# A change to a kernel

A Trainium2 kernel in Tile. Each change is traced through the code before it is run; then its result is given, and at the end why.

## The inputs

From the reference program:

~~~python
D_MODEL = 2048
BATCH = 1
SEQ = 256
DEPTH = 2
N_MIXERS = 2
N_LAYERS_A = (DEPTH + N_MIXERS - 1) // N_MIXERS
N_LAYERS_B = DEPTH // N_MIXERS
CHUNK = 64
EPS = 1e-6
A_HEADS = 8
A_DV = D_MODEL // A_HEADS
A_DK = A_DV // 2
A_QK = A_HEADS * A_DK
A_V = A_HEADS * A_DV
A_IN = 2 * A_QK + 2 * A_V + 4 * A_HEADS
B_EXPAND = 128
B_HEADS = D_MODEL // B_EXPAND
B_DK = B_EXPAND
B_DV = D_MODEL // B_HEADS
B_F = B_HEADS * B_DK
B_V = B_HEADS * B_DV
B_IN = 3 * B_F + 2 * B_V
D_FF = 5504
CONV_W = 3
kernel_name = "hybrid_mlstm_hgrn2_convglu_encoder"
_drawn_inputs = setup_inputs
def setup_inputs(seed: int = 0) -> dict:
    key = jax.random.key(seed)
    ks = jax.random.split(key, 20)
    f32 = jnp.float32
    nrm = lambda k, shape, scale: jax.random.normal(k, shape, f32) * scale
    i_bias = -3.0 + 0.1 * jax.random.normal(ks[0], (N_LAYERS_A, 2, A_HEADS), f32)
    f_bias = jnp.linspace(3.0, 6.0, A_HEADS, dtype=f32) + 0.1 * jax.random.normal(ks[1], (N_LAYERS_A, 2, A_HEADS), f32)
    b_gate = jnp.stack([i_bias[:, 0], f_bias[:, 0], i_bias[:, 1], f_bias[:, 1]], axis=1).reshape(N_LAYERS_A, 4 * A_HEADS)
    return {
        "x": jax.random.normal(ks[2], (BATCH, SEQ, D_MODEL), f32),
        "norm_mix_g": 1.0 + nrm(ks[3], (DEPTH, D_MODEL), 0.02),
        "norm_ffn_g": 1.0 + nrm(ks[4], (DEPTH, D_MODEL), 0.02),
        "mlstm_w_in": nrm(ks[5], (N_LAYERS_A, D_MODEL, A_IN), D_MODEL ** -0.5),
        "mlstm_b_gate": b_gate,
        "mlstm_head_g": 1.0 + nrm(ks[6], (N_LAYERS_A, A_V), 0.02),
        "mlstm_w_out": nrm(ks[7], (N_LAYERS_A, A_V, D_MODEL), A_V ** -0.5),
        "hgrn_w_in": nrm(ks[8], (N_LAYERS_B, D_MODEL, B_IN), D_MODEL ** -0.5),
        "hgrn_lb": nrm(ks[9], (DEPTH, B_F), 0.5),
        "hgrn_head_g": 1.0 + nrm(ks[10], (N_LAYERS_B, B_V), 0.02),
        "hgrn_w_out": nrm(ks[11], (N_LAYERS_B, B_V, D_MODEL), B_V ** -0.5),
        "ffn_w_up": nrm(ks[12], (DEPTH, D_MODEL, 2 * D_FF), D_MODEL ** -0.5),
        "ffn_conv_w": nrm(ks[13], (DEPTH, CONV_W, D_FF), CONV_W ** -0.5),
        "ffn_conv_b": nrm(ks[14], (DEPTH, D_FF), 0.02),
        "ffn_w_down": nrm(ks[15], (DEPTH, D_FF, D_MODEL), D_FF ** -0.5),
        "final_g": 1.0 + nrm(ks[16], (D_MODEL,), 0.02),
    }
def setup_inputs(seed=0):
    import zlib
    import numpy as np
    out = dict(_drawn_inputs(seed))
    spreads = {}
    factors = {'mlstm_head_g': 3.77,
     'hgrn_head_g': 21.318,
     'ffn_conv_b': 3.556,
     'final_g': 8.444,
     'norm_ffn_g': 3.522}
    for name, (base, spread) in spreads.items():
        noise = np.random.default_rng([zlib.crc32(name.encode()), seed]).standard_normal(out[name].shape)
        drawn = base * np.exp(spread * noise) if base else spread * noise
        out[name] = __import__('jax').numpy.asarray(drawn.astype(out[name].dtype))
    for name, factor in factors.items():
        out[name] = (out[name] * factor).astype(out[name].dtype)
    return out
~~~

## The kernel

This version passes the check below. Parts that the changes do not touch are left out, as marked.

~~~python
from contextlib import ExitStack
import numpy as np
import concourse.bass as bass
import concourse.tile as tile
from concourse import mybir
F32 = mybir.dt.float32
F32R = mybir.dt.float32r
I32 = mybir.dt.int32
AF = mybir.ActivationFunctionType
ALU = mybir.AluOpType
PSUM = bass.MemoryType.PSUM
P = 128
T = 256
D = 2048
KT = D // P
FT = 5504 // P
FA = 22
FB = FT - FA
AH = 8
BH = 16
EPS = 1e-6
QSCALE = 128 ** -0.5
BIG = 1.0e4
NEG = -3.0e38
_COLS = [
# ... lines 26 to 32 left out
NPP = _n
STEP = 1.9
SPREAD = 2.4
LOOK = 3
RAW = 3
WB = 4
MORE = 2
MIX = 5
LEAD = 48
TEMP = 3
GATES = 4 * AH
SEVEN = (range(10), range(1, 9)), (range(10), range(1, 8))
FLY = (), (5,), (), ()
FIRST = 7
SPLIT = (0, 1, 6), (0, 1, 6)
END = 3
SCRATCH = 4096
SEVEN_MIX = (2, 4, 6)
QUAD = 32
TMS = (0, 4, 8, 11, 15, 18, 21)
LEVELS = (1, 2, 4, 8, 16, 32, 64)
FINE = 5
C_ID, C_MF, C_MB, C_SUM, C_LV = 0, 128, 384, 640, 768
MASKS = C_LV - C_MF
NCST = C_LV + FINE * QUAD
def trunk_kernel(ctx, tc, xT, x_d, fg_d, pp_d, cst_d, w_gate, w_first, w_aq, w_ak, w_av, w_ao, w_aout, w_ao2,
# ... lines 59 to 61 left out
    keep = ctx.enter_context(tc.tile_pool(name="keep", bufs=1))
    wpool = ctx.enter_context(tc.tile_pool(name="wpool", bufs=1))
    ev = ctx.enter_context(tc.tile_pool(name="ev", bufs=1))
    psm = ctx.enter_context(tc.tile_pool(name="psm", bufs=4, space=PSUM))
    psa = ctx.enter_context(tc.tile_pool(name="psa", bufs=4, space=PSUM))
    pp = keep.tile([P, NPP], F32, name="pp")
    ident = keep.tile([P, P + 32], F32, name="ident")[:, 0:P]
    ones = keep.tile([P, P], F32, name="ones")
    pad = keep.tile([P, 8], F32, name="pad")
    hmx = keep.tile([P, 2], F32, name="mhalf")
    hm = keep.tile([P, 2, D], F32, name="hm")
    def col(name, i):
        o = OFF[name] + i
        return pp[:, o:o + 1]
    def aux(name):
        return psa.tile([P, 512], F32, tag="aux", name=name)
    class Side:
        def __init__(self):
            self.now, self.jobs = 0.0, []
        def push(self, gen):
            self.jobs.append([gen, self.now])
        def step(self, job):
            try:
                job[1] = self.now + (next(job[0]) or STEP)
            except StopIteration:
                self.jobs.remove(job)
        def tick(self, dt):
            self.now += dt
            for job in list(self.jobs):
                if job[1] <= self.now:
                    self.step(job)
        def until(self, ready):
            while not ready():
                assert self.jobs
                for job in list(self.jobs):
                    self.step(job)
        def drain(self):
            self.until(lambda: not self.jobs)
    side, held = Side(), []
    class Chunk:
        def __init__(self, kind, src, nk, x, done, before=None, last=False, swap=(), first=False, paced=False, fixed=False):
            self.last, self.swap, self.first, self.paced, self.fixed = last, swap, first, paced, fixed
            self.kind, self.src, self.nk, self.x, self.done, self.before = kind, src, nk, x, done, before
            self.width = {"fm": 256, "tm": 512, "st": 512}[kind]
    pin = tc.keep_in_program_order
    turns = dict(w=0, t=0)
    def load_raw(src, b0, b1, start=nc.sync.dma_start):
        raw = wpool.tile([P, 2048], F32, tag="raw", bufs=RAW, name="raw")
        start(raw[:, :b1 - b0], src[:, b0:b1])
        return raw
    def split_weights(chunks):
        def parts(r, m, pin=lambda ins: ins, more=None):
            where, bufs = wpool, WB
            if more is not None:
                turns["w"] += 1
                if turns["w"] % 3 == 0:
                    where, bufs = more, MORE
            wh, wl = (where.tile([P, 1024], F32R, tag=n, bufs=bufs, name=n) for n in ("wh", "wl"))
            pin(act.copy(wh[:, :m], r))
            pin(dve.tensor_tensor(wl[:, :m], r, wh[:, :m].bitcast(F32), ALU.subtract))
            return wh, wl
# ... lines 123 to 153 left out
    def temporary(pool_, name):
        ff = pool_.name == "ff"
        return pool_.tile([P, 1536], F32, tag="avc" if ff else name, bufs=TEMP if ff else 2, name=name)
    def split_squares(ch, parts):
        units, raws, kept = (ch.nk + 1) // 2, {}, {}
        side.until(lambda: all(ch.waits))
        def raw(u):
            if u not in raws and u < units:
                n = 1536 if u in ch.stored else min(2048, 1024 * ch.nk - 2048 * u)
                raws[u] = load_raw(ch.src, 2048 * u, 2048 * u + n)
                if u in ch.stored:
                    kept[u] = temporary(ch.pool, "T")
                    nc.sync.dma_start(kept[u], ch.stored[u][:, 0:1536])
                    nc.sync.dma_start(raws[u][:, 1536:2048], ch.stored[u][:, 1536:2048])
            return raws.get(u)
        def combine(u):
            r, T = raw(u), temporary(ch.pool, "T")
            B11, B22, B21, B12 = (r[:, j * 512:(j + 1) * 512] for j in range(4))
            T2, T3, T4 = (T[:, j * 512:(j + 1) * 512] for j in range(3))
            for x, y, out in ((B12, B22, T3), (B12, B11, B12), (B22, B12, T2), (B21, T2, T4)):
                dve.tensor_tensor(out, x, y, ALU.subtract)
            kept[u] = T
        for u in range(units):
            r = raw(u)
            hold = pin if u - 1 in ch.seven and u not in ch.seven else lambda ins: ins
            yield *parts(r[:, 0:1024], 1024, hold, ch.pool), 1
            if u + 1 in ch.seven and u + 1 not in ch.stored:
                combine(u + 1)
            if u in ch.seven:
                yield *parts(kept[u][:, 0:1024], 1024, more=ch.pool), 1
            if 2 * u + 1 < ch.nk:
                yield *parts(r[:, 1024:2048], 1024, hold, ch.pool), 1
            if u in ch.seven:
                yield *parts(kept[u][:, 1024:1536], 512, more=ch.pool), 1
    def banks():
        return [psm.tile([P, 512], F32, tag="mm", name="mm") for _ in range(2)]
    def squares_by_seven(ch, fetch, ready):
        P1, P6, P7, P5 = psm_ = banks() + banks()
        C11, C12, C21, C22 = psa_ = [aux("pc") for _ in range(4)]
        begun = set()
        held.append(ch)
        def product(ps, x, w, stop, pin=lambda ins: ins, bank=None):
            (xh, xl), (wh, wl) = x, w
            bank = bank or id(ps)
            for i, (a, b) in enumerate(((xh, wh), (xh, wl), (xl, wh))):
                pin(pe.matmul(ps, a, b, start=bank not in begun, stop=stop and i == 2))
                begun.add(bank)
        def half(x, t):
            return x[:, t * P:(t + 1) * P], x[:, T + t * P:T + (t + 1) * P]
        def block(p, i):
            return tuple(w[:, i * 512:(i + 1) * 512] for w in p)
        def ending(u0):
            while len(ready) < ch.nk - 2 * u0:
                fetch()
            for t in range(2):
                c, todo, left = (C11, C12, C21, C22)[2 * t:2 * t + 2], [], iter(ready)
                for k in range(2 * u0, ch.nk, 2):
                    p, x0 = next(left)[:2], half(ch.x(k), t)
                    todo += [(0, x0, block(p, 0))]
                    if k + 1 == ch.nk:
                        todo += [(1, x0, block(p, 1))]
                        break
                    q, x1 = next(left)[:2], half(ch.x(k + 1), t)
                    todo += [(1, x1, block(p, 1)), (0, x1, block(q, 0)), (1, x0, block(q, 1))]
                if t:
                    todo.sort(key=lambda o: o[0])
                end = [max(i for i, o in enumerate(todo) if o[0] == j) for j in range(2)]
                tail = [o for o in todo if o[0]] if t else []
                for i, (j, x, w) in enumerate(todo[:len(todo) - len(tail)]):
                    product(c[j], x, w, i == end[j], pin)
                if t:
                    rest, n = psm.tile([P, 512], F32, tag="mm", name="rest"), len(tail) - 1
                    for i, (_, x, w) in enumerate(tail):
                        product(c[1][:, 0:256], x, [v[:, 0:256] for v in w], i == n, pin, id(c[1]))
                    for i, (_, x, w) in enumerate(tail):
                        product(rest[:, 0:256], x, [v[:, 256:512] for v in w], i == n, pin, id(rest))
                    c = (*c, rest)
                ch.half(c, t)
        units, last = (ch.nk + 1) // 2, max(ch.seven)
        alone = max(set(range(units)) - set(ch.seven))
        for u in range(units):
            if ch.last and u == units - END:
                ending(u)
                held.pop()
                return
            fetch()
            p = ready.pop(0)
            end = u == units - 1
            if 2 * u + 1 == ch.nk:
                x = ch.x(2 * u)
                for ps, t, w in ((C11, 0, 0), (C12, 0, 1), (C21, 1, 0), (C22, 1, 1)):
                    product(ps, half(x, t), block(p[:2], w), True)
                side.tick(2.7)
# ... lines 247 to 249 left out
            def products(*them):
                for ps, x, w in them:
                    product(ps, x, w, u == last if ps in psm_ else end)
                    side.tick(0.65)
            def piece():
                fetch()
                q = ready.pop(0)[:2]
                return block(q, 0), block(q, 1)
            B11, B22 = block(p[:2], 0), block(p[:2], 1)
            if u in ch.seven:
                S1, S3, S2, S4 = ch.sums(u)
                products((P1, A11, B11))
                if not end:
                    products((C12, S4, B22))
                T2, T3 = piece()
                products((P6, S2, T2), (P7, S3, T3))
                B21, T1 = piece()
                if not end:
                    products((C11, A12, B21))
                products((P5, S1, T1))
                T4, _ = piece()
                if not end:
                    products((C21, A22, T4))
                if u == last:
# ... lines 274 to 279 left out
            for ps, (x, w), (y, v) in ((C11, (A11, B11), (A12, B21)), (C12, (A11, B12), (A12, B22)),
                                       (C21, (A21, B11), (A22, B21)), (C22, (A21, B12), (A22, B22))):
                product(ps, x, w, False)
                product(ps, y, v, end or ps is C22 and u == alone)
                side.tick(1.3)
        held.pop()
        ch.done(psa_)
    def stream(chunks):
        pieces = split_weights(chunks)
        ready = []
        def fetch():
            p = next(pieces, None)
            if p is not None:
                ready.append(p)
        for _ in range(LOOK):
            fetch()
        for ch in chunks:
# ... lines 297 to 303 left out
            while k < ch.nk:
                fetch()
                wh, wl, n = ready.pop(0)
                if ch.kind == "fm":
                    ops = [(kk, f, part) for kk in range(n) for f in range(2) for part in "hl"]
                    for i in ch.swap:
                        i -= 2 * k
                        if 0 <= i < 2 * n - 1:
                            ops[2 * i + 1:2 * i + 3] = ops[2 * i + 2], ops[2 * i + 1]
                    hold = pin if ch.fixed else lambda ins: ins
                    for kk, f, part in ops:
                        x = ch.x(k + kk)
                        c = kk * ch.width + f * P
                        if part == "h":
                            hold(pe.matmul(ps[f], wh[:, c:c + P], x, start=k + kk == 0, stop=False))
                            continue
# ... lines 320 to 337 left out
    def split(dst, src, gcol, pin=lambda ins: ins):
        pin(act.activation(dst[:, 0:T], src, AF.Copy, scale=gcol))
        pin(dve.scalar_tensor_tensor(dst[:, T:2 * T], src, gcol, dst[:, 0:T].bitcast(F32), ALU.mult, ALU.subtract))
    def fm_sum(mp, ps, dst):
        b = mp.tile([P, T], F32, tag="b", bufs=3, name="b")
        act.copy(b, ps[:, T:2 * T])
        dve.tensor_tensor(dst, ps[:, 0:T], b, ALU.add)
    def fm_scaled(mp, ps, R, dst, scale=None):
        fm_sum(mp, ps, dst)
        if scale is None:
            dve.tensor_tensor(dst, dst, R, ALU.mult)
        else:
            dve.scalar_tensor_tensor(dst, dst, scale, R, ALU.mult, ALU.mult)
    def late(dst, src):
        tc.keep_in_program_order(nc.sync.dma_start(dst, src))
    def aside(dst, src):
        tc.keep_in_program_order(pool.dma_start(dst, src))
    class Norm:
        def __init__(self, gname, goff):
            self.g, self.o = gname, goff
            self.xs, self.rc_, self.R_ = [None] * KT, None, None
        def take(self, k, src, g=None, *pin):
            self.xs[k] = keep.tile([P, 2 * T], F32R, tag=f"xt{k}", name=f"xt{k}")
            split(self.xs[k], src, col(self.g, self.o + k) if g is None else g, *pin)
        def squares(self, c, pin=lambda ins: ins):
            if c == 0:
                self.ss = ev.tile([P, 2, 4], F32, tag="ss8", bufs=2, name="ss8")
            cs = slice(512 * c, 512 * c + 512)
            for t in range(2):
                square(hm[:, t, cs], self.ss[:, t, c:c + 1], pin)
        def total(self, pin=lambda ins: ins):
            ss = self.ss
            pin(dve.tensor_tensor(ss[:, :, 0:2], ss[:, :, 0:2], ss[:, :, 2:4], ALU.add))
            pin(dve.tensor_tensor(ss[:, :, 0:1], ss[:, :, 0:1], ss[:, :, 1:2], ALU.add))
        def add(self, c):
            self.squares(c)
            side.push(self.turn(c))
        def turn(self, c):
            yield 2.5
            while held and not held[-1].rest:
                yield 1.0
            for k0 in (4 * c, 4 * c + 2):
                pz = psm.tile([P, 512], F32, tag="mm", name="pz") if held else aux("pz")
# ... lines 381 to 391 left out
        def finish(self):
            sums = [self.ss[:, t, 0:1] for t in range(2)]
            rc = ev.tile([P, 2], F32, tag="rc", bufs=2, name="rc")
            for t in range(2):
                dve.tensor_scalar(rc[:, t:t + 1], sums[t], 1.0 / D, EPS, ALU.mult, ALU.add)
            pool.tensor_tensor(rc, rc, hmx, ALU.pow)
            self.rc_ = rc
        def spread(self):
            dg = ev.tile([P, T], F32, tag="dg", bufs=1, name="dg")
            for t in range(2):
                dve.tensor_scalar(dg[:, t * P:(t + 1) * P], ident, self.rc_[:, t:t + 1], None, ALU.mult)
            pr = aux("pr")
            for t in range(2):
                pe.matmul(pr[:, t * P:(t + 1) * P], ones[:, 0:P], dg[:, t * P:(t + 1) * P], start=True, stop=True)
            self.R_ = ev.tile([P, T], F32, tag="R", bufs=1, name="R")
            act.copy(self.R_, pr[:, 0:T])
        @property
        def R(self):
            side.until(lambda: self.R_ is not None)
            return self.R_
        @property
        def rc(self):
            side.until(lambda: self.rc_ is not None)
            return self.rc_
        def x(self, k):
            side.until(lambda: self.xs[k] is not None)
            return self.xs[k]
    class FinalNorm:
        def begin(self, mp):
            small = mp.tile([P, 64], F32, name="fss")
            self.ss = small[:, 0:8].rearrange("p (a b) -> p a b", a=2)
            self.rc = small[:, 8:10]
        def load(self):
            self.g = [keep.tile([P, 512], F32, tag=f"xt{c}", name=f"fg{c}") for c in range(4)]
            for c in range(4):
                pool.dma_start(self.g[c], fg_d[:, c * 512:(c + 1) * 512].broadcast_to([P, 512]))
        def add(self, c):
            cs = slice(512 * c, 512 * c + 512)
            for t in range(2):
                square(hm[:, t, cs], self.ss[:, t, c:c + 1])
            side.push(self.scale(c))
        def scale(self, c):
            cs = slice(512 * c, 512 * c + 512)
            yield 3.0
            for t in range(2):
                dve.tensor_tensor(hm[:, t, cs], hm[:, t, cs], self.g[c], ALU.mult)
                yield 2.0
            if c == 1:
                ss = self.ss
                dve.tensor_tensor(ss[:, :, 0:1], ss[:, :, 0:1], ss[:, :, 1:2], ALU.add)
                dve.tensor_scalar(self.rc, ss[:, :, 0], 1.0 / D, EPS, ALU.mult, ALU.add)
        def half(self, ps, t):
            side.drain()
            ss, rc = self.ss[:, t], self.rc[:, t:t + 1]
            dve.tensor_tensor(hm[:, t, 1024:1536], hm[:, t, 1024:1536], ps[0], ALU.add)
            square(hm[:, t, 1024:1536], ss[:, 2:3])
            dve.tensor_scalar(rc, ss[:, 2:3], 1.0 / D, rc, ALU.mult, ALU.add)
            last = keep.tile([P, 512], F32, tag=f"xt{4 + t}", name="fl")
            h = hm[:, t, 1536:2048]
            dve.tensor_tensor(h, h, ps[1], ALU.add)
            m = 256 if t else 512
            dve.scalar_tensor_tensor(last[:, 0:m], h[:, 0:m], 1.0 / D, h[:, 0:m], ALU.mult, ALU.mult, accum_out=ss[:, 3:4])
            dve.tensor_tensor(rc, rc, ss[:, 3:4], ALU.add)
            if t:
                h = h[:, m:512]
                dve.tensor_tensor(h, h, ps[2][:, 0:m], ALU.add)
                dve.scalar_tensor_tensor(last[:, m:512], h, 1.0 / D, h, ALU.mult, ALU.mult, accum_out=ss[:, 2:3])
                dve.tensor_tensor(rc, rc, ss[:, 2:3], ALU.add)
            pool.tensor_tensor(rc, rc, hmx[:, 0:1], ALU.pow)
            pieces = (0, 512), (1024, 1536), (512, 1024), (1536, 2048)
            if t:
# ... lines 463 to 470 left out
    def square(src, total, pin=lambda ins: ins):
        jk = ev.tile([P, 512], F32, tag="jk", bufs=1, name="jk")
        pin(act.activation(jk, src, AF.Square, accum_out=total))
    def head_scale(ss, width):
        rs = ev.tile([P, 2], F32, tag="rs", bufs=6, name="rs")
        dve.tensor_scalar(rs, ss, 1.0 / width, EPS, ALU.mult, ALU.add)
        pool.tensor_tensor(rs, rs, hmx, ALU.pow)
        return rs
    def project(wsrc, nk, x, norm):
        def done(c):
            def f_(ps):
                for t in range(2):
                    h = hm[:, t, 512 * c:512 * c + 512]
                    dve.tensor_tensor(h, h, ps[t], ALU.add)
                if norm is not None:
                    norm.add(c)
            return f_
        return [Chunk("tm", wsrc(c), nk, x, done(c)) for c in range(4)]
    def slot(j, name, more=None):
        where = keep if j < KT else more
        return where.tile([P, 2 * T], F32R, tag=f"yt{j}", name=f"{name}{j}")
    def token_sums(mp, i, a, b, S, last=None):
        m = 384 if last else 512
        sx = mp.tile([P, 2 * m], F32R, tag=f"sx{i}", name="sx")
        for i, (x, y, op) in enumerate(((a[:, P:T], b[:, P:T], ALU.add), (a[:, P:T], a[:, 0:P], ALU.subtract),
                                        (S[:, 0:P], a[:, 0:P], ALU.subtract), (b[:, 0:P], S[:, 2 * P:3 * P], ALU.subtract))):
            dve.tensor_tensor(S[:, i * P:(i + 1) * P], x, y, op)
        act.copy(sx[:, 0:m], S[:, 0:m])
        dve.tensor_tensor(sx[:, m:2 * m], S[:, 0:m], sx[:, 0:m].bitcast(F32), ALU.subtract)
        if last:
            act.copy(last[0], S[:, m:512])
            dve.tensor_tensor(last[1], S[:, m:512], last[0].bitcast(F32), ALU.subtract)
        return [(sx[:, i * P:(i + 1) * P], sx[:, m + i * P:m + (i + 1) * P]) for i in range(m // P)] + ([last] if last else [])
    def pair(src, nk, c0, x, sums, norm, seven):
        def part(t, c):
            o = 512 * (c0 + c)
            return hm[:, t, o:o + 512]
        def mid(ps):
            P1, P6, P7, P5 = ps
            u = ev.tile([P, 512], F32, tag="jk", bufs=1, name="u")
            pin(act.copy(u, P1))
            pin(dve.tensor_tensor(part(0, 0), part(0, 0), P1, ALU.add))
            dve.tensor_tensor(u, u, P6, ALU.add)
            dve.tensor_tensor(part(0, 1), part(0, 1), P5, ALU.add)
            dve.tensor_tensor(part(0, 1), part(0, 1), u, ALU.add)
            dve.tensor_tensor(part(1, 1), part(1, 1), P5, ALU.add)
            dve.tensor_tensor(u, u, P7, ALU.add)
            pool.tensor_tensor(part(1, 0), part(1, 0), u, ALU.add)
            pool.tensor_tensor(part(1, 1), part(1, 1), u, ALU.add)
        def done(ps):
            for c in range(2):
                for t in range(2):
                    h = part(t, c)
                    dve.tensor_tensor(h, h, ps[2 * t + c], ALU.add)
                if norm is not None and c == 0:
                    norm.add(c0)
            if norm is not None:
                side.push(second())
        def second():
            yield 3.0
            norm.add(c0 + 1)
        ch = Chunk("st", src, nk, x, done)
        ch.mid, ch.seven, ch.sums = mid, seven, sums
        ch.stored, ch.waits, ch.pool, ch.ends, ch.rest = {}, (), None, False, False
        return ch
    def prepare(tiles, todo, first, period, finished, start, ahead):
        loaded = []
        def load(i):
            if i < len(todo):
                r = tiles(i)
                for j in range(2):
                    start(r[j], todo[i][0][:, j * 1024:(j + 1) * 1024])
                loaded.append(r)
# ... lines 544 to 564 left out
    def prepare_early(mp, layer, first, period):
        todo, finished = early[layer]
        side.push(prepare(lambda i: [mp.tile([P, 1024], F32, tag=f"p{j}", name="praw") for j in range(2)],
                          todo, first, period, finished, late, False))
    def store(ch, src, u, todo):
        ch.stored[u] = tscr[turns["t"]]
        turns["t"] += 1
        todo.append((src[:, 2048 * u:2048 * (u + 1)], ch.stored[u]))
    def mixed(w, w2, x, norm, close, layer=None):
        c0, _, _, c3 = project(lambda c: w[c // 3], KT, x, norm)
        op, SX, first = ExitStack(), {}, c0.done
        def sums(u):
            side.until(lambda: u in SX)
            return SX[u]
        two = pair(w2, KT, 1, x, sums, norm, SEVEN_MIX)
        if layer is not None:
            for u in SEVEN_MIX:
                store(two, w2, u, early[layer][0])
            two.waits = [early[layer][1]]
        def token():
            for i, u in enumerate(SEVEN_MIX):
                f = temporary(two.pool, "f")
                for j in range(2):
                    y = x(2 * u + j).bitcast(F32)
                    dve.tensor_tensor(f[:, j * T:(j + 1) * T], y[:, 0:T], y[:, T:2 * T], ALU.add)
                SX[u] = token_sums(two.pool, i, f[:, 0:T], f[:, T:2 * T], f[:, 2 * T:4 * T])
                yield 5.0
        def done(ps):
            side.drain()
            close()
            two.pool = op.enter_context(tc.tile_pool(name="op", bufs=1))
            two.pool.tile([P, LEAD], F32, name="lead")
            first(ps)
            side.push(token())
        c0.done, c3.before = done, op.close
        return [c0, two, c3]
    def mlstm(norm, nxt):
        YT = [None] * KT
        H = 64
        stack, startup = ExitStack(), ExitStack()
        masks = stack.enter_context(tc.tile_pool(name="mk", bufs=1)).tile([P, MASKS], F32, name="masks")
        MF, MB, SUM = (masks[:, o - C_MF:o - C_MF + n] for o, n in ((C_MF, 256), (C_MB, 256), (C_SUM, 128)))
        sp = startup.enter_context(tc.tile_pool(name="sp", bufs=1))
        gx = sp.tile([P, KT + KT * T], F32, name="gx")
        wg = sp.tile([P, KT * GATES], F32, name="wg")
        gw = wg.rearrange("p (k c) -> p k c", k=KT)
        hx = gx[:, KT:].rearrange("p (k t) -> p k t", k=KT)
        box = {}
        def load(loaded, follower):
            raws = [keep.tile([P, 512], F32, tag=f"yt{k}", name=f"raw{k}") for k in range(KT)]
            def w(k):
                pin(nc.sync.dma_start(raws[k], w_first[:, k * 512:(k + 1) * 512]))
            def x(q, a, b):
                q.dma_start(gx[:, a:b], xT[:, a:b])
# ... lines 619 to 627 left out
            for b in (0, 2048):
                r = wpool.tile([P, 2048], F32, tag="raw", bufs=RAW, name="raw")
# ... lines 630 to 639 left out
        def first_x(k, pin=None):
            if pin is not None:
                norm.take(k, hx[:, k], gx[:, k:k + 1], pin)
            return norm.xs[k]
        def begin():
            c = stack.enter_context(tc.tile_pool(name="cols", bufs=1))
            box["cc"] = c.tile([P, 2, H], F32, name="cc")
            box["emn"] = c.tile([P, 2, H], F32, name="emn")
            mp = box["mp"] = stack.enter_context(tc.tile_pool(name="ml", bufs=1))
            box["V"] = [mp.tile([P, 2, 2, 258], F32R, name=name) for name in ("Vh", "Vl")]
            for i, v in enumerate(box["V"]):
                for t in range(2):
                    pool.tensor_copy(v[:, t, :, 256:258], pad[:, 4 * i:4 * i + 4].rearrange("p (a b) -> p a b", a=2))
        def gates(gs):
            with tc.tile_pool(name="gt", bufs=1) as gp:
                R = norm.R
                gz = gp.tile([P, T], F32, name="gz")
# ... lines 657 to 660 left out
                xf = gp.tile([H, T], F32, tag="xf", name="xf")
                e = gp.tile([H, T], F32, name="e")
                u = gp.tile([H, T], F32, tag="u", name="u")
                l = gp.tile([H, T], F32, tag="l", name="l")
                lf = gp.tile([H, T], F32, name="lf")
# ... lines 666 to 675 left out
                B = gp.tile([H, T], F32, tag="l", name="B")
# ... lines 677 to 683 left out
                C = gp.tile([H, T + 2], F32, name="C")
                M = gp.tile([H, T + 2], F32, tag="u", name="M")
                m = gp.tile([H, T], F32, tag="xf", name="m")
# ... lines 687 to 693 left out
                def turn():
                    pt = aux("pt")
                    for t in range(2):
                        pe.transpose(pt[:, t * H:(t + 1) * H], C[:, 1 + t * P:1 + (t + 1) * P], ident[0:H, 0:H])
                        pe.transpose(pt[:, P + t * H:P + (t + 1) * H], m[:, t * P:(t + 1) * P], ident[0:H, 0:H])
                    act.copy(box["cc"], pt[:, 0:P].rearrange("p (a b) -> p a b", a=2))
                    act.activation(box["emn"], pt[:, P:2 * P].rearrange("p (a b) -> p a b", a=2), AF.Exp, scale=-1.0)
# ... lines 701 to 707 left out
        def two_parts(ps, name, scale=None):
            z = box["mp"].tile([P, T], F32, tag="qk", bufs=2, name="qk")
            zs = box["mp"].tile([P, 2 * T], F32R, tag=name, bufs=2, name=name)
            fm_scaled(box["mp"], ps, norm.R, z, scale)
            act.copy(zs[:, 0:T], z)
            dve.tensor_tensor(zs[:, T:2 * T], z, zs[:, 0:T].bitcast(F32), ALU.subtract)
            return zs
        def weights(hd):
            mp, cc = box["mp"], box["cc"]
            Mb = mp.tile([P, 2, T], F32, tag="Mb", bufs=2, name="Mb")
            for dr in range(2):
                r = dr * 32 + hd
                pool.dma_start(Mb[:, dr], mscr[r:r + 1].broadcast_to([P, T]))
            W = mp.tile([P, 768], F32, tag="W", bufs=2, name="W")
            for lo, hi, s, dr, t0, mk in segs:
                cs = cc[:, s, dr * 32 + hd:dr * 32 + hd + 1]
                dve.scalar_tensor_tensor(W[:, lo:hi], Mb[:, dr, t0:t0 + hi - lo], cs, mk, ALU.subtract, ALU.max)
            act.activation(W, W, AF.Exp, scale=-1.0)
            return W
        def head(st, j):
# ... lines 728 to 730 left out
            S = aux("S")
# ... lines 732 to 736 left out
            Wh = mp.tile([P, 768], F32R, tag="Wh", bufs=2, name="Wh")
            Wl = mp.tile([P, 768], F32R, tag="Wl", bufs=2, name="Wl")
# ... lines 739 to 741 left out
            y = mp.tile([P, 2, T], F32, tag="y", bufs=2, name="y")
            for t, dr, terms in ((0, 0, ((0, 0),)), (0, 1, ((384, 0), (512, 1))),
# ... lines 744 to 746 left out
                for i, (w, v) in enumerate(parts):
                    pe.matmul(pn[:, 0:258], w, v, start=(i == 0), stop=(i == len(parts) - 1))
                rd = mp.tile([P, 1], F32, tag="rd", bufs=4, name="rd")
                act.activation(rd, pn[:, 256:257], AF.Abs)
# ... lines 751 to 757 left out
            ss = mp.tile([P, 2], F32, tag="ss", bufs=2, name="ss")
            for t in range(2):
                jk = ev.tile([P, 512], F32, tag="jk", bufs=1, name="jk")
                act.activation(jk[:, 0:T], y[:, t], AF.Square, accum_out=ss[:, t:t + 1])
            st["y"][j] = (y, head_scale(ss, 256))
        def finish(st):
            for j in range(2):
                while st["y"][j] is None:
                    yield
                y, rs = st["y"][j]
                pz = aux("pz")
                for t in range(2):
                    dve.scalar_tensor_tensor(y[:, t], y[:, t], rs[:, t:t + 1], st["sg"][:, t, j * T:(j + 1) * T],
                                             ALU.mult, ALU.mult)
                yield
                for t in range(2):
                    for v in range(2):
                        pe.transpose(pz[:, v * T + t * P:v * T + (t + 1) * P], y[:, t, v * P:(v + 1) * P], ident)
                for v in range(2):
                    i = 2 * (2 * st["pr"] + j) + v
                    YT[i] = slot(i, "ya")
                    split(YT[i], pz[:, v * T:(v + 1) * T], col("a_head_g", i))
                yield
        chunks = []
        for pr in range(AH // 2):
            st = dict(pr=pr, y=[None, None], W=[None, None])
            def done_v(ps, pin=lambda ins: ins, st=st):
                Vh, Vl = box["V"]
                for t in range(2):
                    v, sc = ps[t].rearrange("p (a b) -> p a b", a=2), norm.rc[:, t:t + 1]
                    pin(act.activation(Vh[:, t, :, 0:256], v, AF.Copy, scale=sc))
                    pin(dve.scalar_tensor_tensor(Vl[:, t, :, 0:256], v, sc, Vh[:, t, :, 0:256].bitcast(F32),
                                                 ALU.mult, ALU.subtract))
                st["V"] = (Vh, Vl)
            def done_q(ps, st=st):
                st["q"] = [two_parts(ps[j], "q", QSCALE) for j in range(2)]
                for j in range(2):
                    st["W"][j] = weights(2 * st["pr"] + j)
            def done_k(ps, st=st):
                st["k"] = [two_parts(ps[j], "k") for j in range(2)]
                for j in range(2):
                    side.push(head(st, j))
            def done_o(ps, st=st):
                sg = box["mp"].tile([P, 2, 512], F32, tag="sg", bufs=1, name="sg")
                for t in range(2):
                    act.activation(sg[:, t], ps[t], AF.Sigmoid, scale=norm.rc[:, t:t + 1])
                st["sg"] = sg
                side.push(finish(st))
            def gate():
                pin(dve.tensor_tensor(gw, gw, gx[:, 0:KT].unsqueeze(2).broadcast_to([P, KT, GATES]), ALU.mult))
            def sums():
                for c in range(4):
                    norm.squares(c, pin)
                norm.total(pin)
            def done_first(ps, done_v=done_v):
                pq = aux("pq")
                for k in range(KT):
                    o = k % 4 * GATES
                    pin(pe.matmul(pq[o:o + GATES, 0:T], gw[:, k], hx[:, k], start=k < 4, stop=k >= KT - 4))
                startup.close()
                begin()
                gs = box["mp"].tile([P, 768], F32, tag="W", bufs=2, name="gs")[:, 0:T]
                act.copy(gs, pq[:, 0:T])
                norm.finish()
                done_v(ps, note)
                side.push(start(gs))
                prepare_early(box["mp"], 0, 62.0, 25.0)
            last = {}
            def note(ins):
                last[ins.ins.engine] = ins.ins.name
                return pin(ins)
            def behind_v(ins):
                tc.add_manual_dep(ins.ins, last[ins.ins.engine],
                                  mybir.DependencyInfo(mybir.DependencyClass.NoSync, mybir.DependencyReason.DATA),
                                  reason="order")
                return ins
            def start(gs):
                yield 6.0
                norm.spread()
                yield 1.0
                gates(gs)
            if pr == 0:
                chunks.append(Chunk("tm", w_first, KT, first_x, done_first, first=True))
                chunks[0].load, chunks[0].gate, chunks[0].sums, chunks[0].behind_v = load, gate, sums, behind_v
            else:
                chunks.append(Chunk("tm", w_av[pr - 1], KT, norm.x, done_v, paced=True))
            chunks.append(Chunk("fm", w_aq[pr], KT, norm.x, done_q, swap=((), (2,), (1,), (2,))[pr], paced=pr > 0))
            chunks.append(Chunk("fm", w_ak[pr], KT, norm.x, done_k, paced=pr > 0))
            chunks.append(Chunk("tm", w_ao[pr], KT, norm.x, done_o, paced=pr > 0))
        def yx(k):
            side.until(lambda: YT[k] is not None)
            return YT[k]
        return chunks + mixed(w_aout, w_ao2, yx, nxt, stack.close)
    def hgrn(norm, nxt):
        YT = [None] * KT
        stack = ExitStack()
        box = {}
        def begin():
            mp = box["mp"] = stack.enter_context(tc.tile_pool(name="hg", bufs=1))
            box["lv"] = mp.tile([P, 2 * P], F32, name="lv")
            late(box["lv"][:, 0:FINE * QUAD], cst_d[:, C_LV:])
            prepare_early(mp, 1, 30.0, 38.0)
            box["turn"] = 0
            lb = box["lb"] = mp.tile([P, KT], F32, name="lb")
            oml = box["oml"] = mp.tile([P, KT], F32, name="oml")
            t0 = mp.tile([P, 2, KT], F32, name="t0")
            t1 = mp.tile([P, KT], F32, name="t1")
            raw = pp[:, OFF["lb"]:OFF["lb"] + 2 * KT].rearrange("p (a b) -> p a b", a=2)
            dve.tensor_tensor(t1, raw[:, 0], raw[:, 1], ALU.max)
            for i in range(2):
                dve.tensor_tensor(t0[:, i], raw[:, i], t1, ALU.subtract)
# ... lines 869 to 876 left out
        def blocks(z, h):
            return bass.AP(z.tensor, z.offset, [list(z.ap[0]), [640, 2], [2 * h, T // (2 * h)], [T + h, 2], [1, h]])
        def gview(g, n, h):
            return bass.AP(g.tensor, g.offset + 1, [list(g.ap[0]), [n, 2], [2, n // 2], [n - 1, 2], [0, h]])
        def take(hd, what, ps):
            mp = box["mp"]
            st = heads[hd]
            if what == 0:
                st["q"] = mp.tile([P, T], F32, tag="q", bufs=2, name="q")
                fm_scaled(mp, ps, norm.R, st["q"], box["oml"][:, hd:hd + 1])
                st["QK"] = mp.tile([P, 1280], F32, tag="QK", bufs=2, name="QK")
                st["G"] = mp.tile([P, 768], F32, tag="G0", bufs=2, name="G")
# ... lines 889 to 891 left out
            KZ, QZ, G = st["QK"][:, 0:512], st["QK"][:, 640:1152], st["G"]
            z = mp.tile([P, T], F32, tag="z", bufs=2, name="z")
# ... lines 894 to 902 left out
            else:
                st["ks"] = mp.tile([P, T], F32, tag="ks", bufs=2, name="ks")
                pool.tensor_tensor(st["ks"], KZ[:, 0:T], KZ[:, T:2 * T], ALU.add)
                side.push(head(hd))
        def head(hd):
            mp = box["mp"]
            st = heads[hd]
            while hd and "done" not in heads[hd - 1]:
                yield 0.3
            QK = st["QK"]
            KZ, QZ = QK[:, 0:640], QK[:, 640:1280]
            q, ks, G = st["q"], st["ks"], st["G"]
            AT = mp.tile([P, 4, P], F32, tag="AT", bufs=2, name="AT")
            AD = mp.tile([P, 2, QUAD], F32, tag="AD", bufs=2, name="AD")
            def gather(h):
                i = box["turn"] % (4 + MIX)
                box["turn"] += 1
                if i < 4:
                    m = keep.tile([P, 2, T], F32, tag=f"yt{KT - 4 + i}", name=f"kq{i}")
                else:
                    m = mp.tile([P, 2, T], F32, tag="kq", bufs=MIX, name="kq")
                act.copy(m, blocks(QK, h))
                return m[:, 0], m[:, 1]
            def product(pd, k, q, n, at):
                for b in range(8):
                    o, c, t = b % 4 * QUAD, b // 4 * pd.shape[1] // 2, at(b)
                    c += t % P if pd.shape[1] == T else 0
                    pe.matmul(pd[o:o + QUAD, c:c + n], k[:, b * QUAD:(b + 1) * QUAD], q[:, t:t + n], start=True, stop=True)
            def both(ps):
                return ps.rearrange("p (a b) -> p a b", a=2)
# ... lines 933 to 937 left out
            for li, h in enumerate(LEVELS):
                two, by = blocks(QK, h), gview(G, n, h)
                for j in range(2):
                    dve.tensor_tensor(two[:, j], two[:, j], by[:, j], ALU.mult)
                if h < 64:
                    ms.append(gather(2 * h))
                    n //= 2
                    G2 = mp.tile([P, 3 * n], F32, tag=f"G{h}", bufs=2, name="G2")
                    pool.tensor_tensor(G2, G[:, 0:6 * n:2], G[:, 1:6 * n:2], ALU.mult)
                    G = G2
# ... lines 948 to 972 left out
            y = mp.tile([P, T], F32, tag="y", bufs=4, name="y")
            ss = mp.tile([P, 2], F32, tag="ss", bufs=2, name="ss")
# ... lines 975 to 979 left out
            for t in range(2):
                jk = ev.tile([P, 512], F32, tag="jk", bufs=1, name="jk")
                act.activation(jk[:, 0:P], y[:, t * P:(t + 1) * P], AF.Square, accum_out=ss[:, t:t + 1])
            st["y"] = (y, head_scale(ss, 128))
        def finish(qd, four):
            for j in range(4):
                hd = 4 * qd + j
                while "y" not in heads[hd]:
                    yield
                y, rs = heads[hd]["y"]
                for t in range(2):
                    c = slice(t * P, (t + 1) * P)
                    dve.scalar_tensor_tensor(y[:, c], y[:, c], rs[:, t:t + 1], four["sg"][:, t, j * P:(j + 1) * P],
                                             ALU.mult, ALU.mult)
                yield
                pz = aux("pz")
                for t in range(2):
                    c = slice(t * P, (t + 1) * P)
                    pe.transpose(pz[:, c], y[:, c], ident)
                YT[hd] = slot(hd, "yb")
                split(YT[hd], pz[:, 0:T], col("b_head_g", hd))
        heads = [dict() for _ in range(BH)]
        chunks, vs, gs, fs = [], [], [], []
        for qd in range(BH // 4):
            four = dict()
            def done_v(ps, four=four):
                four["V"] = box["mp"].tile([P, 2, 512], F32, tag="V", bufs=1, name="V")
                for t in range(2):
                    act.activation(four["V"][:, t], ps[t], AF.Copy, scale=norm.rc[:, t:t + 1])
            def done_g(ps, four=four, qd=qd):
                sg = four["sg"] = box["mp"].tile([P, 2, 512], F32, tag="sg", bufs=1, name="sg")
                for t in range(2):
                    act.activation(sg[:, t], ps[t], AF.Sigmoid, scale=norm.rc[:, t:t + 1])
                    dve.scalar_tensor_tensor(sg[:, t], ps[t], norm.rc[:, t:t + 1], sg[:, t], ALU.mult, ALU.mult)
                side.push(finish(qd, four))
# ... lines 1015 to 1017 left out
                def done_i(ps, i=i, qd=qd):
                    for f in range(2):
                        r = 2 * i + f
                        take(4 * qd + r // 3, r % 3, ps[f])
# ... lines 1022 to 1031 left out
        def yx(k):
            side.until(lambda: YT[k] is not None)
            return YT[k]
        return chunks + mixed(w_bout, w_bo2, yx, nxt, stack.close, 1)
    def ffn(layer, norm, nxt):
        stack = ExitStack()
        ending = isinstance(nxt, FinalNorm)
        box = {}
        chunks, pairs, lists = [], [], []
        def begin():
            box["mp"] = stack.enter_context(tc.tile_pool(name="ff", bufs=1))
            box["mp"].tile([P, LEAD], F32, name="lead")
            for ch in pairs:
                ch.pool = box["mp"]
            if ending:
                nxt.begin(box["mp"])
        def done_up(f, i, GT, SX, seven, end):
            def go(ps):
# ... lines 1050 to 1052 left out
                else:
                    avc = mp.tile([P, 1024], F32, tag=("wh", "wl")[end + 2], bufs=MORE, name="avc")
# ... lines 1055 to 1058 left out
                def rest():
                    av = avc[:, 0:2 * T].rearrange("p (a b) -> p a b", a=2)
                    dve.tensor_tensor(av, av, R.unsqueeze(1).broadcast_to([P, 2, T]), ALU.mult)
                    yield 0.65
                    cw = [col("conv_w", (layer * 3 + w) * FT + f) for w in range(3)]
                    act.activation(c, a, AF.Identity, bias=col("conv_b", layer * FT + f), scale=cw[1])
                    dve.scalar_tensor_tensor(c[:, 1:T], a[:, 0:T - 1], cw[0], c[:, 1:T], ALU.mult, ALU.add)
                    yield 0.65
# ... lines 1067 to 1073 left out
                    dve.tensor_tensor(g[:, T:2 * T], c, g[:, 0:T].bitcast(F32), ALU.subtract)
                    GT.append(g)
                    if i % 2 and i // 2 in seven:
                        yield 1.3
                        n = seven.index(i // 2)
                        z = GT[i - 1][:, P:T], GT[i - 1][:, T + P:2 * T]
                        SX[i // 2] = token_sums(mp, n, box["c"], c, avc[:, 0:2 * T], z)
# ... lines 1081 to 1087 left out
        for part, (f0, nf) in enumerate(((0, FA), (FA, FB))):
            GT, SX, todo, finished, seven = [], {}, [], [], SEVEN[layer][part]
            lists.append((todo, finished))
            def prep(todo=todo, finished=finished, nf=nf):
                if not pairs[0].pool:
                    begin()
                side.push(prepare(lambda i: [box["mp"].tile([P, 1024], F32, tag=("wh", "wl")[i % 2], bufs=MORE, name="praw")
                                             for _ in range(2)],
                                  todo, 18.0, (nf * 10.4 - 26.0) / len(todo) - 2.5, finished, aside, True))
            for i in range(nf):
                chunks.append(Chunk("fm", w_up[layer, f0 + i], KT, norm.x, done_up(f0 + i, i, GT, SX, seven, i - nf),
                                    prep if i == 0 else None,
                                    swap=(0, 2) if part and i == 0 else (3,) if f0 + i == 1 else (), paced=True,
                                    fixed=part + i > 0))
            def two(src, c0, norm, seven, fly, shares, GT=GT, SX=SX, nf=nf):
                def x(k):
                    side.until(lambda: len(GT) > k)
                    return GT[k]
                def sums(u):
                    side.until(lambda: u in SX)
                    return SX[u]
                ch = pair(src, nf, c0, x, sums, norm, seven)
                ch.waits, left = [], [u for u in seven if u not in fly]
                for n, (todo, finished) in zip(shares, [early[layer]] + lists):
                    for u in left[:n]:
                        store(ch, src, u, todo)
                    if n:
                        ch.waits.append(finished)
                    left = left[n:]
                assert not left
                pairs.append(ch)
                return ch
            w0, w1 = w_d0[layer][:, f0 * 1024:(f0 + nf) * 1024], w_d3[layer] if part else w_d1[layer]
            fly = FLY[2 * layer + part]
            n = len(seven) - len(fly)
            chunks.append(two(w0, 0, nxt if part else None, seven, fly, (0, 0, n) if part else (FIRST, n - FIRST)))
            chunks.append(two(w1, 2, nxt if part and not ending else None, seven, fly, SPLIT[layer] if part else (0, n)))
            if part:
                chunks[-1].last = ending
                if ending:
                    chunks[-2].before, chunks[-1].half = nxt.load, nxt.half
                else:
                    chunks[-1].ends = True
        return chunks, stack.close
    pool.memset(ones, 1.0)
    pool.memset(hmx, -0.5)
# ... lines 1134 to 1141 left out
    chunks = mlstm(n0, n1)
# ... lines 1143 to 1146 left out
    def swap():
        close0()
        b()
# ... lines 1150 to 1155 left out
def _cols(w, width):
    K, N = w.shape
    v = w.reshape(K // P, P, N // width, width).transpose(2, 1, 0, 3)
    return np.ascontiguousarray(v).reshape(N // width, P, (K // P) * width)
def _pcol(v):
    return np.asarray(v).reshape(-1, P).T
# ... lines 1162 to 1174 left out
def layout(x, norm_mix_g, norm_ffn_g, mlstm_w_in, mlstm_b_gate, mlstm_head_g, mlstm_w_out, hgrn_w_in, hgrn_lb,
           hgrn_head_g, hgrn_w_out, ffn_w_up, ffn_conv_w, ffn_conv_b, ffn_w_down, final_g):
    A = np.asarray
# ... lines 1178 to 1182 left out
    def squares(v):
        m = len(v) // 2
        w = v[:2 * m].reshape(m, 2, P, 2, 512)
        w = np.stack([w[:, 0, :, 0], w[:, 1, :, 1], w[:, 1, :, 0], w[:, 0, :, 1]], axis=2)
        w = w.transpose(1, 0, 2, 3).reshape(P, m * 2048)
        return np.ascontiguousarray(np.concatenate([w, v[2 * m:].transpose(1, 0, 2, 3).reshape(P, -1)], axis=1))
    def outer(w):
        return np.ascontiguousarray(_cols(w, 512)[[0, 3]]), squares(w.reshape(KT, P, 4, 512)[:, :, 1:3])
# ... lines 1191 to 1214 left out
def build(nc, ins, out_shape=(2, P, D), **kw):
    ap = {k: nc.dram_tensor("in_" + k, a.shape, mybir.dt.from_np(a.dtype), kind="ExternalInput").ap()
          for k, a in ins.items()}
    out = nc.dram_tensor("out", out_shape, F32, kind="ExternalOutput").ap()
    mscr = nc.dram_tensor("mscr", (64, T), F32, kind="Internal").ap()
    tscr = nc.dram_tensor("tscr", (len(SEVEN_MIX) + 2 * sum(len(s) for layer in SEVEN for s in layer), P, 2048), F32, kind="Internal").ap()
    with tile.TileContext(nc, schedule_with_timeline_sim=True) as tc:
        with ExitStack() as ctx:
            trunk_kernel(ctx, tc, ap["xT"], ap["x"], ap["fg"], ap["pp"], ap["cst"], ap["w_gate"], ap["w_first"],
                         ap["w_aq"], ap["w_ak"], ap["w_av"],
                         ap["w_ao"], ap["w_aout"], ap["w_ao2"], ap["w_bq"], ap["w_bv"], ap["w_bg"],
                         ap["w_bout"], ap["w_bo2"], ap["w_up"], ap["w_d0"], ap["w_d1"], ap["w_d3"], out, mscr, tscr, **kw)
def kernel(**inputs):
    import concourse.bacc as bacc
    from concourse.bass_utils import run_bass_kernel_spmd
    ins = layout(**inputs)
    nc = bacc.Bacc("TRN2", target_bir_lowering=False, num_devices=1, dynamic_dma_scratch_size=SCRATCH)
    build(nc, ins)
    r = run_bass_kernel_spmd(nc, [{"in_" + k: a for k, a in ins.items()}], core_ids=[0])
    got = r.results[0]["out"]
    return np.ascontiguousarray(got).reshape(1, T, D)
~~~

## The check

Each version is built for the chip and then run in the instruction-level simulator with its race detector on. The run must end, and the outputs must be finite and agree with the reference within bounds. A version can fail by a data race, a semaphore race, a deadlock, NaN or inf, wrong values, a read of memory that it has not written, or a refusal by the build. The simulator fills memory that was never written with NaN and refuses most reads of bytes that still belong to an earlier tile. Tile gives a tile its slot at its first write; tiles of one tag take their slots in the order in which the code first writes them, while other ready work may be reordered; a deadlock over slots is found when the kernel is built. The race detector takes semaphore waits and drains, with what follows from them, as order. Queue order serves between TensorE's matmuls and transposes, except in the row-tile case below; on another engine it does not order a compute instruction's write after an earlier compute instruction's read, whatever the distance. It also counts as data races, when nothing orders them, two engines on one PSUM bank and 32-partition quadrant, reads included; two matmuls from different row tiles of one tiling mode into one bank and quadrant; and two Pool instructions in which different Q7 cores both read or both write the same 16 partitions, the cores being counted from each operand's start partition. A wait on an engine's compute instruction covers its earlier compute instructions. Most reads of SBUF or PSUM bytes last written under another tensor's name are refused, padding included.

## Change 1, to the kernel above

~~~diff
--- before.py
+++ after.py
@@ -41,10 +41,10 @@
 LEAD = 48
 TEMP = 3
 GATES = 4 * AH
-SEVEN = (range(10), range(1, 9)), (range(10), range(1, 8))
-FLY = (), (5,), (), ()
-FIRST = 7
-SPLIT = (0, 1, 6), (0, 1, 6)
+SEVEN = (range(10), range(9)), (range(10), range(8))
+FLY = ((), ()), ((5,), ()), ((), ()), ((), ())
+FIRST = 9, 10
+SPLIT = (0, 3, 6), (0, 4, 4)
 END = 3
 SCRATCH = 4096
 SEVEN_MIX = (2, 4, 6)
@@ -233,6 +233,7 @@
         alone = max(set(range(units)) - set(ch.seven))
         for u in range(units):
             if ch.last and u == units - END:
+                assert id(C22) not in begun
                 ending(u)
                 held.pop()
                 return
@@ -448,8 +449,8 @@
             dve.tensor_scalar(rc, ss[:, 2:3], 1.0 / D, rc, ALU.mult, ALU.add)
             last = keep.tile([P, 512], F32, tag=f"xt{4 + t}", name="fl")
             h = hm[:, t, 1536:2048]
-            dve.tensor_tensor(h, h, ps[1], ALU.add)
             m = 256 if t else 512
+            dve.tensor_tensor(h[:, 0:m], h[:, 0:m], ps[1][:, 0:m], ALU.add)
             dve.scalar_tensor_tensor(last[:, 0:m], h[:, 0:m], 1.0 / D, h[:, 0:m], ALU.mult, ALU.mult, accum_out=ss[:, 3:4])
             dve.tensor_tensor(rc, rc, ss[:, 3:4], ALU.add)
             if t:
@@ -821,7 +822,7 @@
                 norm.finish()
                 done_v(ps, note)
                 side.push(start(gs))
-                prepare_early(box["mp"], 0, 62.0, 25.0)
+                prepare_early(box["mp"], 0, 55.0, 19.0)
             last = {}
             def note(ins):
                 last[ins.ins.engine] = ins.ins.name
@@ -856,7 +857,7 @@
             mp = box["mp"] = stack.enter_context(tc.tile_pool(name="hg", bufs=1))
             box["lv"] = mp.tile([P, 2 * P], F32, name="lv")
             late(box["lv"][:, 0:FINE * QUAD], cst_d[:, C_LV:])
-            prepare_early(mp, 1, 30.0, 38.0)
+            prepare_early(mp, 1, 30.0, 27.0)
             box["turn"] = 0
             lb = box["lb"] = mp.tile([P, KT], F32, name="lb")
             oml = box["oml"] = mp.tile([P, KT], F32, name="oml")
@@ -1119,9 +1120,10 @@
                 return ch
             w0, w1 = w_d0[layer][:, f0 * 1024:(f0 + nf) * 1024], w_d3[layer] if part else w_d1[layer]
             fly = FLY[2 * layer + part]
-            n = len(seven) - len(fly)
-            chunks.append(two(w0, 0, nxt if part else None, seven, fly, (0, 0, n) if part else (FIRST, n - FIRST)))
-            chunks.append(two(w1, 2, nxt if part and not ending else None, seven, fly, SPLIT[layer] if part else (0, n)))
+            m, n = (len(seven) - len(f) for f in fly)
+            early_ = FIRST[layer]
+            chunks.append(two(w0, 0, nxt if part else None, seven, fly[0], (0, 0, m) if part else (early_, m - early_)))
+            chunks.append(two(w1, 2, nxt if part and not ending else None, seven, fly[1], SPLIT[layer] if part else (0, n)))
             if part:
                 chunks[-1].last = ending
                 if ending:
~~~

### Trace

1. The hunks in order.
- Constants: `SEVEN` part 1 becomes `range(9)` and `range(8)`. `FLY` becomes one pair per part, `FIRST` one number per layer, and `SPLIT` gets new values. They touch the stored units, the `sx` tags, the `tscr` rows and the PSUM first writes.
- `squares_by_seven`: an assert that `id(C22)` is not in `begun` before `ending`.
- `FinalNorm.half`: the add of `ps[1]` shrinks to columns `0:m` of `h`.
- `prepare_early` in `mlstm`: 62.0/25.0 become 55.0/19.0.
- `prepare_early` in `hgrn`: period 38.0 becomes 27.0.
- `ffn`: `m` and `n` come from the pair `fly`; `shares` use `FIRST[layer]`, `m` and `n`.

2. Do the shares cover every stored unit, so that `assert not left` holds?
- Layer 0 part 0: m = n = 10. `w0` takes (9, 1) and `w1` takes (0, 10).
- Layer 0 part 1: `fly` = ((5,), ()), so m = 8 and n = 9. `w0` takes (0, 0, 8) and `w1` takes (0, 3, 6), which sums to 9.
- Layer 1 part 0: `w0` takes (10, 0) and `w1` takes (0, 10).
- Layer 1 part 1: `w0` takes (0, 0, 8) and `w1` takes (0, 4, 4), which sums to 8.

All four close. A zero share adds no wait because of `if n:`. At part 1, `[early[layer]] + lists` has three entries, which matches the three shares.

3. Does `tscr` hold all the rows? `store` is called by `mixed` for layer 1 (3 units) and by `ffn` for 10+10+8+9 and 10+10+8+8, which is 76 in all. The tensor has 3 + 2*(10+9+10+8) = 77 rows. The highest index is 75, so it is in bounds.

4. Unit 0 is now in `seven` for part 1. Who writes `kept[0]`? `combine(u + 1)` runs for units 1 and up only, so a flown unit 0 would have no `kept[0]`. The only flown unit is 5, so unit 0 is always in `ch.stored`. `raw(0)` then loads 1536 columns, fills `kept[0]` from `ch.stored[0][:, 0:1536]` and fills `raws[0][:, 1536:2048]` from the same row. The pieces at u=0 are `r[0:1024]`, `kept[0:1024]`, `r[1024:2048]` and `kept[1024:1536]`, all covered. At u=4 of layer 0 part 1 `w0`, `combine(5)` reads `raw(5)` loaded with 2048 columns, because 5 is not stored. At u=9, `hold` is `pin` (8 is in `seven`, 9 is not). At u=10, n = min(2048, 21504-20480) = 1024, one piece.

5. Are the stored rows written before they are read? `side.until(lambda: all(ch.waits))` stands before the first `raw`, and `ch.waits` holds the `finished` list of each non-zero share. `w1` of layer 0 part 1 waits for `lists[0]` (3 units) and `lists[1]` (6 units). The body of `prepare` is partly left out, so the point at which it appends to `finished` is not visible; its lists are only longer or shorter. `lists` lengths are 1+10+3 = 14, 8+6 = 14, 0+10+4 = 14 and 8+4 = 12, so `len(todo)` is never zero in the period.

6. Do the faster early jobs outlive their pool? `early[0]` holds 9 jobs: 55 + 9*19 = 226, against 62 + 7*25 = 237 before. `early[1]` holds 3 + 10 = 13 jobs: 30 + 351 = 381, against 30 + 380 = 410. Even if late, `done` in `mixed` calls `side.drain()` before `close()`, so the pool cannot close under a live job. The tags `p0` and `p1` keep their size.

7. Sums for unit 0 in part 1. `done_up` calls `token_sums(mp, n, ...)` with `n = seven.index(i // 2)`. For i=1, n=0, tag `sx0`; for i=17 in layer 0, n=8, tag `sx8`. Part 0 already uses `sx0` to `sx9` at the same width, so no tag is added and the `ff` pool does not grow. Does overwriting `GT[0][:, P:T]` with S4 lose an operand? The overwritten half is the t=1 half of `x(2u)`. The printed products of a seven-unit use A11, A12, A22 and S1 to S4, never A21. The assignment of the A names is left out, but `half` and the ordering in `ending` place A21 in that half. `ending` reads only k from 16 up, while the overwritten tiles are GT[0] to GT[14], even indices. This closes on `for k in range(2 * u0, ch.nk, 2)` with `u0` = 8.

8. PSUM starts, ordinary chunks. For layer 0 part 1, unit 0 starts P1, C12, P6, P7, C11, P5 and C21, each through `start=bank not in begun`. C22 is not touched through u=8. At u=9, which is in neither `seven` nor the end, the four-bank loop starts C22 with A21·B12 over all 512 columns, and u=10 stops all four with `True`. So `done` reads a fully written C22. Layer 1 part 1 `w0` has u=8, 9 and 10 do the same. `last` is 8 and 7, as before the change, so the P banks stop and reach `mid` at the same units.

9. Could the late first write of C22 let another `aux` tile take its slot in between? `psa` has 4 slots, three held by C11, C12 and C21. While `held` is not empty, `turn` takes `pz` from `psm`, and it waits on `held[-1].rest`. `spread` needs `aux("pr")`, but it needs the total of all four column groups, and group 3 is added by `second()` only after `done` of the last pair. `FinalNorm` takes no PSUM. The remaining printed `aux` calls belong to `mlstm` and `hgrn`. So the fourth slot stays for C22. The lines around `mid` (274 to 279) are left out; the printed code shows nothing there for C22.

10. The `ending` chunk of layer 1. `begun` after u=7 holds the four P banks and C11, C12 and C21, so the new assert holds on the printed lines. At t=0 the main loop adds to C11 and C12 in full. At t=1, `tail` holds the j=1 products. `product(c[1][:, 0:256], ..., id(c[1]))` now starts with `start=True`, because C22 is not begun; the later ones accumulate. The Trainium skill's PSUM page says that the first matmul's flag clears the written bits of the whole bank. Does that destroy anything? C22 held nothing before, and no other group shares its bank; `rest` is a separate `psm` tile with its own start.

11. What of C22[:, 256:512], now never written? The old `dve.tensor_tensor(h, h, ps[1], ALU.add)` would read it. The new line reads `ps[1][:, 0:m]` with m = 256 for t=1. Columns 256:512 of `h` then receive `ps[2][:, 0:m]`, that is `rest[:, 0:256]`, which is fully written. The units 0 to 7 contribute to those columns through `mid` (`part(1, 1)` gets P5 and then u), into `hm` itself. For t=0, m = 512 and C12 is complete. `m` is assigned before its first use. The operands are two F32 inputs with one in PSUM, legal on VectorE.

12. Bank pressure at unit 0. `psm` has 4 slots, P1, P6, P7 and P5 need all four, and unit 0 now claims them one unit sooner. At the `w0` to `w1` turn, `mid` of `w0` reads them at u=8 or 7, before units 9 and 10 end. A `pz` from an earlier norm add waits for `rest`, which is before the new P tiles only if it was issued earlier in code. No cycle appears. The `avc` slots: T for unit 0 follows the `avc` tiles of i up to 18, while i=19 and 20 take `wh`/`wl`, so no later `avc` tile is needed to free it. `stream` and `rest` are partly left out, so slot orders inside them stay unseen.

13. Weighing. Counts, rows, waits and the accumulation groups all close. The riskiest new access is the read of C22 in `FinalNorm.half`, which no longer has its upper half written; it closes on `ps[1][:, 0:m]` together with `ps[2][:, 0:m]`. What remains is a possible slot cycle in unseen lines through the shifted turns of `wh`/`wl`, with no printed line that produces it. The forecast is a pass.

Verdict before the run: it passes the check (chance of passing: 80 in 100).

### Result

The version passed the check. It also gave the right result on a Trainium2 chip.

## Why change 1 passed

A near version read memory that it had not written, or went out of bounds:

~~~text
RuntimeError: Attempt to read data for psum tensor pc_23714 (id: 500) accessed memory that's potentially conflicting with
  - pc_23257 (line 77, 
~~~

From that version to this one:

~~~diff
--- before.py
+++ after.py
@@ -234,4 +234,5 @@
         for u in range(units):
             if ch.last and u == units - END:
+                assert id(C22) not in begun
                 ending(u)
                 held.pop()
@@ -449,6 +450,6 @@
             last = keep.tile([P, 512], F32, tag=f"xt{4 + t}", name="fl")
             h = hm[:, t, 1536:2048]
-            dve.tensor_tensor(h, h, ps[1], ALU.add)
             m = 256 if t else 512
+            dve.tensor_tensor(h[:, 0:m], h[:, 0:m], ps[1][:, 0:m], ALU.add)
             dve.scalar_tensor_tensor(last[:, 0:m], h[:, 0:m], 1.0 / D, h[:, 0:m], ALU.mult, ALU.mult, accum_out=ss[:, 3:4])
             dve.tensor_tensor(rc, rc, ss[:, 3:4], ALU.add)
~~~

The most fragile place is C22, the `psa` tile that `FinalNorm.half` gets as `ps[1]` at t=1 in layer 1's last chunk. Before the change unit 0 was outside `range(1, 8)`, so the four-bank loop started C22 over all 512 columns; that protected the full-width add. With `range(8)`, units 0 to 7 never touch C22. Its first writes come in `ending` and cover only `c[1][:, 0:256]`; the other half goes to `rest`. The line that keeps the change right is `dve.tensor_tensor(h[:, 0:m], h[:, 0:m], ps[1][:, 0:m], ALU.add)` with m = 256. Columns 256:512 of `h` get `ps[2][:, 0:m]`, and units 0 to 7 reach them through `mid`.

The near version keeps `dve.tensor_tensor(h, h, ps[1], ALU.add)`. It reads columns 256:512, which still belong to the slot's earlier `pc` tile, as the refusal of `pc_23714` against `pc_23257` says. The message as printed does not name the instruction, but the only other line that differs is an assert, so this is the read that was refused. The new assert only records that C22 is unstarted.

The rule is the checker's: it refuses most reads of an earlier tile's bytes, this one included. The PSUM page adds that `first_mm` clears bits, not data, so on a chip stale sums would likely enter `h` (not run).

The trace in hindsight. The forecast was right. Step 11 decided it, with step 10 showing that C22 starts in `ending` on 256 columns only. Recounted: 76 stored rows against 77, shares summing to 8 and 9 in layer 0 part 1 and 8 and 8 in layer 1 part 1, 9 and 13 early jobs, for which step 6's sums give 226 and 381. Steps 5, 7, 9 and 12 leaned on left-out lines: the body of `prepare`, the A names, the rest of `turn`, the `avc` branch. The pass settles the doubt over a slot cycle for this build, and the run shows no refused read of a stored row.

To carry over. When a change moves the first matmul of an accumulator to a place that writes only part of its columns, check that every reader of that tile is narrowed to the written columns and that the rest arrive by another path.
